# A change to a kernel

A Trainium2 kernel in raw Bass. Each change is traced through the code before it is run; then its result is given, and at the end why.

## The inputs

From the reference program:

~~~python
D_MODEL = 2048
BATCH = 1
SEQ = 256
DEPTH = 1
CHUNK = 64
Q_BLOCK = 128
MIX_WIDTH = D_MODEL
EPS = 1e-6
MLA_HEADS = 8
MLA_Q_LORA = 512
MLA_KV_LORA = 256
MLA_NOPE = 128
MLA_ROPE = 64
MLA_V = 128
ROPE_BASE = 10000.0
SB_HEADS = 8
SB_DIM = 64
FOX_HEADS = 8
FOX_DIM = 64
IN_SIZES = (MLA_Q_LORA, MLA_KV_LORA, MLA_ROPE, 3 * SB_HEADS * SB_DIM, 3 * FOX_HEADS * FOX_DIM, FOX_HEADS)
IN_WIDTH = MLA_Q_LORA + MLA_KV_LORA + MLA_ROPE + 3 * SB_HEADS * SB_DIM + 3 * FOX_HEADS * FOX_DIM + FOX_HEADS
OUT_SIZES = (MLA_HEADS * MLA_V, SB_HEADS * SB_DIM, FOX_HEADS * FOX_DIM)
D_FF = 4 * D_MODEL
kernel_name = 'hybrid_mla_stickbreak_fox_block'
_drawn_inputs = setup_inputs
def setup_inputs(seed: int = 0) -> dict:
    key = jax.random.key(seed)
    ks = jax.random.split(key, 20)
    n = jax.random.normal
    f32 = jnp.float32
    L, D = DEPTH, D_MODEL
    return {
        'x': n(ks[0], (BATCH, SEQ, D), f32),
        'c': n(ks[1], (BATCH, D), f32),
        'w_ada': n(ks[2], (L, D, 6 * D), f32) * (0.5 * D ** -0.5),
        'b_ada': n(ks[3], (L, 6 * D), f32) * 0.01,
        'norm_mix': 1.0 + 0.02 * n(ks[4], (L, D), f32),
        'w_in': n(ks[5], (L, D, IN_WIDTH), f32) * D ** -0.5,
        'q_norm': 1.0 + 0.02 * n(ks[6], (L, MLA_Q_LORA), f32),
        'w_uq': n(ks[7], (L, MLA_Q_LORA, MLA_HEADS * (MLA_NOPE + MLA_ROPE)), f32) * MLA_Q_LORA ** -0.5,
        'kv_norm': 1.0 + 0.02 * n(ks[8], (L, MLA_KV_LORA), f32),
        'w_ukv': n(ks[9], (L, MLA_KV_LORA, MLA_HEADS * (MLA_NOPE + MLA_V)), f32) * MLA_KV_LORA ** -0.5,
        'b_forget': 0.1 * n(ks[10], (L, FOX_HEADS), f32),
        'out_norm': 1.0 + 0.02 * n(ks[11], (L, MIX_WIDTH), f32),
        'w_out': n(ks[12], (L, MIX_WIDTH, D), f32) * MIX_WIDTH ** -0.5,
        'norm_ffn': 1.0 + 0.02 * n(ks[13], (L, D), f32),
        'w_ff1': n(ks[14], (L, D, D_FF), f32) * D ** -0.5,
        'w_ff2': n(ks[15], (L, D_FF, D), f32) * D_FF ** -0.5,
        'final_norm': 1.0 + 0.02 * n(ks[16], (D,), f32),
    }
def setup_inputs(seed=0):
    import zlib
    import numpy as np
    out = dict(_drawn_inputs(seed))
    spreads = {}
    factors = {'b_ada': 2.997,
     'norm_mix': 8.0,
     'q_norm': 8.0,
     'kv_norm': 8.0,
     'b_forget': 8.0,
     'out_norm': 21.845,
     'norm_ffn': 16.76,
     'final_norm': 24.563}
    for name, (base, spread) in spreads.items():
        noise = np.random.default_rng([zlib.crc32(name.encode()), seed]).standard_normal(out[name].shape)
        drawn = base * np.exp(spread * noise) if base else spread * noise
        out[name] = __import__('jax').numpy.asarray(drawn.astype(out[name].dtype))
    for name, factor in factors.items():
        out[name] = (out[name] * factor).astype(out[name].dtype)
    return out
~~~

## The kernel

This version passes the check below. Parts that the changes do not touch are left out, as marked.

~~~python
from contextlib import ExitStack
import numpy as np
import concourse.bass as bass
from concourse import mybir
P = 128
D, S, FF = 2048, 256, 8192
EPS = 1e-6
KT = D // P
H, QL, KVL, NOPE, ROPE, VD = 8, 512, 256, 128, 64, 128
DH = 64
CHUNK, ROPE_BASE = 64, 10000.0
MASKED = -1e30
BW = 512
UK = 2
UC = UK * BW
RING = 4
LAG = RING
AHEAD = LAG + RING
U_IN = 8 * (KT // UK)
U_UQ, U_UKV = 3 * (QL // P // UK), 4 * (KVL // P // UK)
U_LAT = U_UQ + U_UKV
LAT_ENDS = [1, 3, 5, 6, 7, 8, 9]
U_OUT = (D // BW) * (KT // UK)
HALF = FF // 2 // P
U_FF1 = (FF // 2 // BW) * (KT // UK)
U_FF2 = (D // BW) * (HALF // UK)
B_LAT = U_IN
B_OUT = B_LAT + U_LAT
B_FF = B_OUT + U_OUT
UNITS = B_FF + 2 * (U_FF1 + U_FF2)
ADA = 4
SH_A, SC_A, G_A, SH_M, SC_M, G_M = range(6)
QT = KT // 4
QC = KT
A_GA, A_SHM, A_SCM, A_GM, A_END = 64, 96, 128, 160, 192
def ada_of(a):
    pair, side, half = a // 4, a % 2, a % 4 // 2
    if a < A_GA:
        return (SC_A, SH_A)[side], pair, half
    return (G_A, SH_M, SC_M, G_M)[a // 32 - 2], pair % 8 * 2 + side, half
USE_XS = 0
USE_IN = 1
USE_LSTAT = 33
USE_LAT = 34
USE_ROT, USE_VM, USE_VS = 41, 42, 43
USE_OT = 44
USE_OUT = 46
USE_FFN = 50
USE_FF1A, USE_FF2A, USE_FF1B, USE_FF2B, USE_END = 51, 59, 63, 71, 75
READY = {use: n + 1 for n, use in enumerate((
    USE_XS, USE_LSTAT, USE_ROT, USE_VM, USE_VS, USE_OT, USE_OT + 1, USE_FFN, USE_END))}
R_MIX, R_CQ, R_CKV, R_O, R_FFN = 0, 8, 10, 11, 19
C_C, C_B, C_MIX, C_FFN, C_OUT, C_FIN, C_QN, C_KVN, C_BF, C_ONE = np.cumsum(
    [0, D // P, 6 * KT, KT, KT, KT, KT, QL // P, KVL // P, 1]).tolist()
C_END = C_ONE + P
K_ID, K_ROT, K_COS, K_SIN, K_FOX, K_SB, K_MLA, K_SEG, K_SEL = np.cumsum(
    [0, P, P, S, S, 3 * P, 3 * P, 3 * P, 3 * P]).tolist()
K_END = K_SEL + H
F32, F32R = mybir.dt.float32, mybir.dt.float32r
ALU, ACT, AX = mybir.AluOpType, mybir.ActivationFunctionType, mybir.AxisListType
SB, ML, FX, HEADS = 0, 1, 2, 3 * H
def kind(i):
    return i % 3
def place(i):
    return (0, 2, 1)[kind(i)] * H + i // 3
def width(i):
    return VD if kind(i) == ML else DH
def softmaxes(i):
    return i - (i + 2) // 3
SCORE, MASK, SOFT, STICK, WEIGH, TURN, COPY, MIX, READ, SUM = range(10)
STEPS = HEADS + SUM
ZM = WEIGH - MASK + 1
T_CQ, T_CKV, T_KR, T_F, T_SB, T_FX = 0, 4, 6, 7, 8, 20
def hybrid_block(nc, xt_in, cols_in, consts_in, w_ada, weights, c_row, out):
    ctx = ExitStack()
    with ctx:
        def sb(name, shape, dt=F32, at=ctx):
            return at.enter_context(nc.sbuf_tensor(name, shape, dt))
        def sem(name):
            return ctx.enter_context(nc.semaphore(name))
        raw = sb("raw", [P, RING, UK, BW])
        w_hi = sb("w_hi", [P, RING, UK, BW], F32R)
        w_lo = sb("w_lo", [P, RING, UK, BW], F32R)
        xT = sb("xT", [P, KT, S])
        ada = sb("ada", [P, ADA, D // 2])
        c_rep = sb("c_rep", [P, D])
        tmp = sb("tmp", [P, 4, S])
# ... lines 88 to 111 left out
        with ExitStack() as r:
            pT = sb("pT", [P, 32, S], F32, r)
            consts = sb("consts", [P, K_END], F32, r)
            v_mla = sb("v_mla", [P, 2, H * VD], F32, r)
            o_tok1 = sb("o_tok1", [P, D], F32, r)
            with ExitStack() as v:
                lat = sb("lat", [P, 6, 2, S], F32R, v)
            zm = sb("zm", [P, ZM, 3 * P], F32, r)
            el = sb("el", [P, 2, 3 * P], F32, r)
            stick = sb("stick", [P, 2, 3 * P], F32, r)
        act = sb("act", [P, HALF, 2, S], F32R)
        ssq = sb("ssq", [P, 4, S])
        sq = sb("sq", [P, 4, S])
        v_sb = pT[:, T_CQ:T_CQ + 4, :].rearrange("p a b -> p (a b)").rearrange("p (t n) -> p t n", t=2)
        v_fx = pT[:, T_SB + 8:T_SB + 12, :].rearrange("p a b -> p (a b)").rearrange("p (t n) -> p t n", t=2)
        o_tok = [o_tok0, o_tok1]
        rope_raw = tmp
        ones = cols[:, C_ONE:C_ONE + P]
        ident = consts[:, K_ID:K_ID + P]
        def scratch(t):
            return t[:, :, :].rearrange("p a b -> p (a b)")
        probs = [scratch(tmp)[:, i * 384:i * 384 + 384] for i in range(2)]
        probsT = [scratch(tmp2)[:, i * 384:i * 384 + 384] for i in range(2)]
        osq = [scratch(t)[:, 768:1024] for t in (tmp, tmp2)]
        ps = [ctx.enter_context(nc.psum_tensor(f"ps{i}", [P, 4, 512], F32)) for i in range(2)]
        ld_cols, ld_x, ld_const, ld_out = sem("ld_cols"), sem("ld_x"), sem("ld_const"), sem("ld_out")
        raw_full = [sem(f"raw_full{i}") for i in range(RING)]
        ada_full = [sem(f"ada_full{i}") for i in range(ADA)]
        hi_done = sem("hi_done")
        lo_done = sem("lo_done")
        unit_used = sem("unit_used")
        psum_ready = sem("psum_ready")
        psum_free = sem("psum_free")
        ada_done = sem("ada_done")
        silu_step = sem("silu_step")
        c_saved, c_spread = sem("c_saved"), sem("c_spread")
        one_added = sem("one_added")
        gain_ready = sem("gain_ready")
        zeroed = sem("zeroed")
        x_new = sem("x_new")
        sq_done = sem("sq_done")
        ssq_done = sem("ssq_done")
        mean_done, root_done, rstd_ready = sem("mean_done"), sem("root_done"), sem("rstd_ready")
        t_ready = sem("t_ready")
        op_hi, op_lo = sem("op_hi"), sem("op_lo")
        relu_done, relu2, squared = sem("relu_done"), sem("relu2"), sem("squared")
        act_hi, act_lo = sem("act_hi"), sem("act_lo")
        cq_summed = sem("cq_summed")
        part_done = sem("part_done")
        rope_term, rope_done = sem("rope_term"), sem("rope_done")
        v_copied = sem("v_copied")
        forget_step = sem("forget_step")
        neg_f_ready = sem("neg_f_ready")
        fox_filled = sem("fox_filled")
        fox_b_ready = sem("fox_b_ready")
        q_scaled = sem("q_scaled")
        scores_done = sem("scores_done")
        masked = sem("masked")
        max_done = sem("max_done")
        abs_done, exp_done, ln_done = sem("abs_done"), sem("exp_done"), sem("ln_done")
        softplus_done, stick_done, log_p_done = sem("softplus_done"), sem("stick_done"), sem("log_p_done")
        probs_ready, probs_turned, probs_copied = sem("probs_ready"), sem("probs_turned"), sem("probs_copied")
        out_ready = sem("out_ready")
        inverse_done = sem("inverse_done")
        out_read, out_squared, out_summed = sem("out_read"), sem("out_squared"), sem("out_summed")
        normed_vec, normed_pool = sem("normed_vec"), sem("normed_pool")
        result_ready = sem("result_ready")
        block = ctx.enter_context(nc.Block())
        def set_of(use):
            return ps[use % 2][:, 0:2, :].rearrange("p b (h t) -> p (b h) t", h=2)
        def scaled(n):
            return n - 8 if n >= R_FFN else n
        def head_col(i):
            return VD * (i // 3) if kind(i) == ML else H * VD + DH * place(i)
        @block.sync
        def _(sp):
            def load_unit(u):
                slot = u % RING
                if u >= RING:
                    sp.wait_ge(lo_done, u - RING + 1)
                sp.dma_start(raw[:, slot, :, :].rearrange("p k n -> p (k n)"),
                             weights[u, :, :]).then_inc(raw_full[slot], 16)
            def load_ada(a):
                slot = a % ADA
                if a >= ADA:
                    sp.wait_ge(ada_done, a - ADA + 1)
                sp.dma_start(ada[:, slot, :], w_ada[a, :, :]).then_inc(ada_full[slot], 16)
            sp.dma_start(cols[:, :], cols_in).then_inc(ld_cols, 16)
            load_ada(0)
            sp.dma_start(xT[:, :, :].rearrange("p k t -> p (k t)"), xt_in).then_inc(ld_x, 16)
            load_ada(1)
            load_ada(2)
            for a in range(3, ADA):
                load_ada(a)
            for u in range(RING):
                load_unit(u)
            for a in range(8):
                load_ada(a + ADA)
            load_unit(RING)
            load_unit(RING + 1)
            for a in range(8, 12):
                load_ada(a + ADA)
            load_unit(RING + 2)
            load_unit(RING + 3)
            for a in range(12, 16):
                load_ada(a + ADA)
            for q in range(4):
                if q == 3:
                    sp.dma_start(consts[:, :], consts_in).then_inc(ld_const, 16)
                for b in range(8):
                    load_unit(QC * q + AHEAD + 2 * b)
                    load_unit(QC * q + AHEAD + 2 * b + 1)
                    for a in range(2):
                        load_ada(16 * (q + 1) + 2 * b + a + ADA)
            loaded = AHEAD
            for n in range(7):
                for u in range(loaded, LAT_ENDS[n] + 1 + AHEAD):
                    load_unit(B_LAT + u)
                loaded = LAT_ENDS[n] + 1 + AHEAD
                for a in range(2):
                    load_ada(A_GA + 16 + 2 * n + a + ADA)
            for a in range(A_GA + 30, A_SCM):
                load_ada(a + ADA)
            for j in range(U_OUT):
                load_unit(B_OUT + AHEAD + j)
                load_ada(A_SCM + j + ADA)
            for j in range(UNITS - B_FF - AHEAD):
                load_unit(B_FF + AHEAD + j)
                if j % 2 == 1 and A_GM + j // 2 + ADA < A_END:
                    load_ada(A_GM + j // 2 + ADA)
            for j in range(4):
                sp.wait_ge(result_ready, 4 * j + 4)
                src = (tmp, tmp2, sq, ssq)[j]
                sp.dma_start(out[:, 4 * j * S:(4 * j + 4) * S], scratch(src)).then_inc(ld_out, 16)
            sp.wait_ge(ld_out, 64)
        @block.scalar
        def _(sc):
            def hi(u0, step, it, j):
                slot = (u0 + j) % RING
                sc.wait_ge(raw_full[slot], 16 * ((u0 + j) // RING + 1) + (16 * step // RING) * it)
                if u0 + j >= RING:
                    sc.wait_ge(unit_used, u0 + j - RING + 1 + step * it)
                sc.activation(w_hi[:, slot, :, :], raw[:, slot, :, :], ACT.Copy).then_inc(hi_done, 1)
            def square(blocks, it, blk, added):
                sc.wait_ge(x_new, 4 * blocks + 8 * it)
                sc.wait_ge(ssq_done, added)
                sc.activation(sq[:, :, :], xT[:, blk:blk + 4, :], ACT.Square).then_inc(sq_done, 1)
            def square_tiles(blocks, added):
                sc.wait_ge(ssq_done, added)
                for n in range(4):
                    sc.wait_ge(x_new, 4 * blocks - 3 + n)
                    sc.activation(sq[:, n, :], xT[:, KT - 4 + n, :], ACT.Square).then_inc(sq_done, 1)
            def root(n, halves=1):
                sc.wait_ge(mean_done, n)
                sc.activation(rstd[:, 0:halves, :], rstd[:, 0:halves, :], ACT.Sqrt).then_inc(root_done, 1)
            def operand_hi(n, dst, bias):
                sc.wait_ge(t_ready, scaled(n) + 1)
                t = tmp[:, 2 * (n % 2):2 * (n % 2) + 2, :]
                if bias is None:
                    sc.activation(dst[:, :, 0, :], t, ACT.Copy).then_inc(op_hi, 1)
                else:
                    sc.activation(dst[:, 0, 0, :], t[:, 0, :], ACT.Identity, bias=bias[:, 0:1])
                    sc.activation(dst[:, 1, 0, :], t[:, 1, :], ACT.Identity, bias=bias[:, 1:2]).then_inc(op_hi, 1)
            sc.wait_ge(ld_cols, 16)
            sc.activation(c_act[:, :], cols[:, C_C:C_C + KT], ACT.Exp, scale=-1.0).then_inc(silu_step, 1)
            sc.wait_ge(silu_step, 4)
            sc.dma_start(c_row.rearrange("(p j) -> p j", p=P), c_act[:, :]).then_inc(c_saved, 16)
            sc.wait_ge(c_saved, 16)
            sc.dma_start(c_rep[:, :], c_row.unsqueeze(0).to_broadcast([P, D])).then_inc(c_spread, 16)
            sc.wait_ge(ld_x, 16)
            for b in range(4):
                if b:
                    sc.wait_ge(ssq_done, b)
                sc.activation(sq[:, :, :], xT[:, 4 * b:4 * b + 4, :], ACT.Square).then_inc(sq_done, 1)
            for j in range(RING):
                hi(0, 0, 0, j)
            root(1)
            def mix_hi(j):
                sc.wait_ge(ada_done, 8 * j + 8)
                operand_hi(R_MIX + j, hT[:, 2 * j:2 * j + 2, :, :], mod[:, SH_A, 2 * j:2 * j + 2])
            mix_hi(0)
            mix_hi(1)
            for q in range(4):
                for b in range(8):
                    hi(QC * q + LAG, 0, 0, 2 * b)
                    hi(QC * q + LAG, 0, 0, 2 * b + 1)
                    if q < 3 and b == 4:
                        mix_hi(2 * q + 2)
                if q < 3:
                    mix_hi(2 * q + 3)
            sc.wait_ge(part_done, 32)
            for i, n in ((0, 4), (1, 2)):
                if i:
                    sc.wait_ge(cq_summed, 1)
                sc.activation(tmp2[:, 0:n, :], pT[:, T_CQ + 4 * i:T_CQ + 4 * i + n, :],
                              ACT.Square).then_inc(sq_done, 1)
            root(2, halves=2)
            for n in range(3):
                operand_hi(R_CQ + n, lat[:, 2 * n:2 * n + 2, :, :], None)
            fx = foxB[0:H, 0, :]
            fl = foxB[0:H, 1, :]
            sc.wait_ge(forget_step, 1)
            sc.activation(fl, fx, ACT.Abs).then_inc(forget_step, 1)
            sc.wait_ge(forget_step, 2)
            sc.activation(fl, fl, ACT.Exp, scale=-1.0).then_inc(forget_step, 1)
            sc.wait_ge(forget_step, 3)
            sc.activation(fl, fl, ACT.Ln, bias=cols[0:H, C_ONE:C_ONE + 1]).then_inc(forget_step, 1)
            sc.wait_ge(forget_step, 6)
            sc.activation(foxG[32:32 + H, :], foxA[0:H, :], ACT.Copy, scale=-1.0).then_inc(neg_f_ready, 1)
            for n, e in enumerate(LAT_ENDS):
                for u in range(LAG if n == 0 else LAT_ENDS[n - 1] + 1 + LAG, e + 1 + LAG):
                    hi(B_LAT, 0, 0, u)
            sc.wait_ge(psum_ready, READY[USE_VM])
            sc.activation(v_mla[:, 0, :], ps[USE_VM % 2][:, 0:2, :].rearrange("p a b -> p (a b)"),
# ... lines 326 to 328 left out
            def soft_parts(i):
                n = i // 3
                e = el[:, n % 2, :]
                sc.wait_ge(masked, i + 1)
                if n >= 2:
                    sc.wait_ge(stick_done, n - 1)
                sc.activation(e, zm[:, i % ZM, :], ACT.Abs).then_inc(abs_done, 1)
                sc.wait_ge(abs_done, n + 1)
                sc.activation(e, e, ACT.Exp, scale=-1.0).then_inc(exp_done, 1)
                sc.wait_ge(exp_done, n + 1)
                sc.activation(e, e, ACT.Ln, bias=cols[:, C_ONE:C_ONE + 1]).then_inc(ln_done, 1)
            def weights_of(i):
                p = probs[i % 2]
                if i >= 2:
                    sc.wait_ge(probs_turned, i - 1)
                if kind(i) == SB:
                    sc.wait_ge(log_p_done, i // 3 + 1)
                    sc.activation(p, zm[:, i % ZM, :], ACT.Exp).then_inc(probs_ready, 1)
                else:
                    sc.wait_ge(max_done, 2 * softmaxes(i) + 2)
                    sc.activation(p[:, 0:P], zm[:, i % ZM, 0:P], ACT.Exp, bias=mx[:, place(i), 0:1],
                                  accum_out=row[:, place(i), 0:1])
                    sc.activation(p[:, P:3 * P], zm[:, i % ZM, P:3 * P], ACT.Exp, bias=mx[:, place(i), 1:2],
                                  accum_out=row[:, place(i), 1:2]).then_inc(probs_ready, 1)
            def copy_pt(i):
                sc.wait_ge(probs_turned, i + 1)
                if i >= 2:
                    sc.wait_ge(out_ready, i - 1)
                sc.activation(probsT[i % 2], ps[0][:, 2 + i % 2, 0:3 * P], ACT.Copy).then_inc(probs_copied, 1)
            for t in range(STEPS):
                if 0 <= t - SOFT < HEADS and kind(t - SOFT) == SB:
                    soft_parts(t - SOFT)
                if 0 <= t - WEIGH < HEADS:
                    weights_of(t - WEIGH)
                if 0 <= t - COPY < HEADS:
                    copy_pt(t - COPY)
            sc.wait_ge(mean_done, 3)
            sc.activation(hss[:, :, :], hss[:, :, :], ACT.Sqrt).then_inc(root_done, 1)
            for j in range(8):
                use = USE_OT + j // 4
                if j % 4 == 0:
                    sc.wait_ge(psum_ready, READY[use])
                for k in range(2):
                    c = C_OUT + 2 * j + k
                    ins = sc.activation(hT[:, 2 * j + k, 0, :], ps[use % 2][:, j % 4, k * S:(k + 1) * S],
                                        ACT.Copy, scale=cols[:, c:c + 1])
                ins.then_inc(op_hi, 1)
            for b in range(4):
                for j in range(8):
                    hi(B_OUT + LAG, 0, 0, 8 * b + j)
                if b < 3:
                    square(b + 1, 0, 4 * b, 4 + b)
            square_tiles(4, 7)
            root(4)
            for j in range(8):
                if j == 0:
                    sc.wait_ge(ada_done, A_SCM)
                operand_hi(R_FFN + j, hT[:, 2 * j:2 * j + 2, :, :], mod[:, SH_M, 2 * j:2 * j + 2])
            for half in range(2):
                base = B_FF + half * (U_FF1 + U_FF2)
                use1 = (USE_FF1A, USE_FF1B)[half]
                for it in range(4):
                    for b in range(2):
                        for j in range(8):
                            hi(base + LAG, 16, it, 8 * b + j)
                        sc.wait_ge(unit_used, base + 8 * b + 8 + 16 * it)
                        sc.wait_ge(squared, 8 * half + b + 2 * it)
                        sc.activation(tmp[:, :, :], set_of(use1 + b + 2 * it), ACT.Relu).then_inc(relu_done, 1)
                        sc.wait_ge(relu2, 8 * half + b + 1 + 2 * it)
                        sc.activation(act[:, 4 * b + 8 * it:4 * b + 8 * it + 4, 0, :], tmp2[:, :, :],
                                      ACT.Copy).then_inc(act_hi, 1)
                def down(it, last=False):
                    for b in range(2):
                        for j in range(16):
                            if not (last and b == 1 and j >= 16 - LAG):
                                hi(base + U_FF1 + LAG, 32, it, 16 * b + j)
                        if last and b == 1:
                            square_tiles(12, 10)
                        elif half == 1:
                            square(8 + b + 1, it, 4 * b + 8 * it, 7 + b + 2 * it)
                if half == 0:
                    for it in range(2):
                        down(it)
                else:
                    down(0)
                    down(1, last=True)
            root(5)
        @block.gpsimd
        def _(gp):
            def add_squares(n):
                gp.wait_ge(sq_done, n)
                gp.tensor_tensor(ssq[:, :, :], ssq[:, :, :], sq[:, :, :], ALU.add).then_inc(ssq_done, 1)
            gp.memset(ssq[:, :, :], 0.0).then_inc(zeroed, 1)
            gp.wait_ge(zeroed, 1)
            for b in range(4):
                add_squares(b + 1)
            gp.wait_ge(part_done, 32)
            gp.memset(foxA[:, :], 0.0).then_inc(fox_filled, 1)
            gp.memset(foxG[:, :], 0.0).then_inc(fox_filled, 1)
            gp.wait_ge(fox_filled, 2)
            gp.memset(foxA[32:32 + H, :], 1.0).then_inc(fox_filled, 1)
            gp.wait_ge(fox_filled, 3)
            gp.memset(foxG[0:H, :], 1.0).then_inc(fox_filled, 1)
            gp.wait_ge(fox_filled, 4)
            def stick_weight(i):
                gp.wait_ge(stick_done, i // 3 + 1)
                z = zm[:, i % ZM, :]
                gp.tensor_tensor(z, z, stick[:, i // 3 % 2, :], ALU.subtract).then_inc(log_p_done, 1)
            def fox_operand(i):
                n = i // 3
                if n >= 2:
                    gp.wait_ge(scores_done, i - 5)
                gp.tensor_scalar(foxB[:, n % 2, :], foxG[:, :], consts[:, K_SEL + n:K_SEL + n + 1], None,
                                 ALU.mult).then_inc(fox_b_ready, 1)
            def out_square(i):
                d = width(i)
                gp.wait_ge(out_read, i + 1)
                if i >= 2:
                    gp.wait_ge(out_summed, i - 1)
                for q in range(2):
                    o = o_tok[q][:, head_col(i):head_col(i) + d]
                    ins = gp.tensor_tensor(osq[i % 2][:, q * d:q * d + d], o, o, ALU.mult)
                ins.then_inc(out_squared, 1)
            gp.wait_ge(neg_f_ready, 1)
            for t in range(STEPS):
                if t + 2 < HEADS and kind(t + 2) == FX:
                    fox_operand(t + 2)
                if 0 <= t - STICK < HEADS and kind(t - STICK) == SB:
                    stick_weight(t - STICK)
                if 0 <= t - READ < HEADS:
                    out_square(t - READ)
            gp.wait_ge(inverse_done, 2 * H + 1)
            o = o_tok[1][:, H * VD:].rearrange("p (h d) -> p h d", d=DH)
            gp.tensor_tensor(o, o, hss[:, 0:2 * H, 1].unsqueeze(2).to_broadcast([P, 2 * H, DH]),
                             ALU.mult).then_inc(normed_pool, 1)
            gp.memset(ssq[:, :, :], 0.0).then_inc(zeroed, 1)
            gp.wait_ge(zeroed, 2)
            for b in range(3):
                add_squares(6 + b + 1)
            gp.wait_ge(psum_ready, READY[USE_FFN])
            gp.memset(ssq[:, :, :], 0.0).then_inc(zeroed, 1)
            gp.wait_ge(zeroed, 3)
            for b in range(3):
                add_squares(13 + b + 1)
        @block.vector
        def _(ve):
            def lo(u):
                slot = u % RING
                ve.wait_ge(hi_done, u + 1)
                ve.tensor_tensor(w_lo[:, slot, :, :], raw[:, slot, :, :],
                                 w_hi[:, slot, :, :].bitcast(F32), ALU.subtract).then_inc(lo_done, 1)
            def ada_tile(a):
                slot = a % ADA
                g, kt, half = ada_of(a)
                first = half_sum[:, a % 2:a % 2 + 1] if half else (plus_one[:, kt:kt + 1] if g == SC_A else plus_one[:, KT + kt:KT + kt + 1] if g == SC_M
                         else cols[:, C_B + KT * g + kt:C_B + KT * g + kt + 1])
                ve.wait_ge(ada_full[slot], 16 * (a // ADA + 1))
                if a >= 2:
                    ve.wait_ge(ada_done, a - 1)
                ve.tensor_tensor_reduce(out=ada[:, slot, :], in0=ada[:, slot, :], scale=1.0, scalar=first,
                                        in1=c_rep[:, half * D // 2:(half + 1) * D // 2], op0=ALU.mult, op1=ALU.add,
                                        accum_out=mod[:, g, kt:kt + 1] if half else half_sum[:, a % 2:a % 2 + 1]
                                        ).then_inc(ada_done, 1)
            def mean(use, bank, half, width):
                return ve.tensor_scalar(rstd[:, half, :], ps[use % 2][:, bank, 0:S], 1.0 / width, EPS,
                                        ALU.mult, ALU.add)
            def invert(n, done, halves=1):
                ve.wait_ge(root_done, n)
                ve.reciprocal(rstd[:, 0:halves, :], rstd[:, 0:halves, :]).then_inc(rstd_ready, 1)
                ve.wait_ge(rstd_ready, done)
            def make_gain(g, c, k0, n, last):
                ve.wait_ge(ada_done, last + 1)
                ve.tensor_tensor(gain[:, k0:k0 + n], mod[:, g, k0:k0 + n], cols[:, c + k0:c + k0 + n],
                                 ALU.mult).then_inc(gain_ready, 1)
            def slot_of(n):
                return tmp[:, 2 * (n % 2):2 * (n % 2) + 2, :]
            def scaled_pair(n, src, g, half):
                if n >= 2:
                    ve.wait_ge(op_lo, n - 1)
                for k in range(2):
                    ins = ve.scalar_tensor_tensor(out=slot_of(n)[:, k, :], in0=src[:, k, :], scalar=g[:, k:k + 1],
                                                  in1=rstd[:, half, :], op0=ALU.mult, op1=ALU.mult)
                ins.then_inc(t_ready, 1)
            def operand_lo(n, dst, bias):
                ve.wait_ge(op_hi, n + 1)
                if bias is None:
                    ve.tensor_tensor(dst[:, :, 1, :], slot_of(n), dst[:, :, 0, :].bitcast(F32),
                                     ALU.subtract).then_inc(op_lo, 1)
                else:
                    for k in range(2):
                        ins = ve.scalar_tensor_tensor(out=dst[:, k, 1, :], in0=slot_of(n)[:, k, :],
                                                      scalar=bias[:, k:k + 1], in1=dst[:, k, 0, :].bitcast(F32),
                                                      op0=ALU.add, op1=ALU.subtract)
                    ins.then_inc(op_lo, 1)
            def norm_t(r0, j):
                scaled_pair(r0 + j, xT[:, 2 * j:2 * j + 2, :], gain[:, 2 * j:2 * j + 2], 0)
            def norm_lo(r0, shift, j):
                operand_lo(r0 + j, hT[:, 2 * j:2 * j + 2, :, :], mod[:, shift, 2 * j:2 * j + 2])
            def read_block(dst, use, used, add=False):
                ve.wait_ge(unit_used, used)
                if add:
                    return ve.tensor_tensor(dst, dst, set_of(use), ALU.add)
                return ve.tensor_copy(dst, set_of(use))
            def gate_block(use, used, step, blocks, blk, g, it):
                ve.wait_ge(unit_used, used + step * it)
                for n in range(4):
                    x = xT[:, blk + n, :]
                    ins = ve.scalar_tensor_tensor(out=x, in0=set_of(use)[:, n, :], scalar=mod[:, g, blk + n:blk + n + 1],
                                                  in1=x, op0=ALU.mult, op1=ALU.add).then_inc(x_new, 1)
                ve.wait_ge(x_new, 4 * blocks + 4 + 8 * it)
                ve.sem_inc(psum_free, 1)
            ve.sem_inc(psum_free, 1)
            ve.wait_ge(ld_cols, 16)
            for n, g in enumerate((SC_A, SC_M)):
                ve.tensor_scalar(plus_one[:, n * KT:(n + 1) * KT], cols[:, C_B + KT * g:C_B + KT * g + KT], 1.0, None,
                                 ALU.add).then_inc(one_added, 1)
            ve.wait_ge(silu_step, 1)
            den = small[:, 0:KT]
            ve.tensor_scalar(den, c_act[:, :], 1.0, None, ALU.add).then_inc(silu_step, 1)
            ve.wait_ge(silu_step, 2)
            ve.reciprocal(den, den).then_inc(silu_step, 1)
            ve.wait_ge(silu_step, 3)
# ... lines 551 to 553 left out
            def mix_gain(j):
                make_gain(SC_A, C_MIX, 2 * j, 2, 8 * j + 7)
                ve.wait_ge(gain_ready, j + 1)
# ... lines 557 to 579 left out
            for q in range(4):
                for b in range(8):
                    u = QC * q + 2 * b
                    lo(u + LAG)
                    lo(u + LAG + 1)
                    ada_tile(16 * (q + 1) + 2 * b)
                    ada_tile(16 * (q + 1) + 2 * b + 1)
                    if q < 3 and b == 4:
                        mix_gain(2 * q + 2)
                        norm_t(R_MIX, 2 * q + 2)
                    if q < 3 and b == 5:
                        norm_lo(R_MIX, SH_A, 2 * q + 2)
                    if q < 3 and b == 7:
                        mix_gain(2 * q + 3)
                        norm_t(R_MIX, 2 * q + 3)
# ... lines 595 to 598 left out
                    ve.sem_inc(psum_free, 1)
                    if q < 3 and b == 7:
                        norm_lo(R_MIX, SH_A, 2 * q + 3)
            ve.wait_ge(psum_ready, READY[USE_LSTAT])
# ... lines 603 to 623 left out
            ve.wait_ge(fox_filled, 2)
            ve.tensor_tensor_scan(foxA[0:H, :], consts[0:H, K_SEG:K_SEG + 1].to_broadcast([H, S]), fx, 0.0,
                                  ALU.mult, ALU.add).then_inc(forget_step, 1)
            dests = [q_nope[:, 0:4, :], q_nope[:, 4:8, :], rope_raw[:, :, :], k_nope[:, 0:4, :],
                     k_nope[:, 4:8, :], vT[:, 0:4, :], vT[:, 4:8, :]]
            for n, e in enumerate(LAT_ENDS):
                for u in range(LAG if n == 0 else LAT_ENDS[n - 1] + 1 + LAG, e + 1 + LAG):
                    lo(B_LAT + u)
                ada_tile(A_GA + 16 + 2 * n)
                ada_tile(A_GA + 16 + 2 * n + 1)
                read_block(dests[n], USE_LAT + n, B_LAT + e + 1).then_inc(psum_free, 1)
            ada_tile(A_GA + 30)
            ada_tile(A_GA + 31)
            ve.wait_ge(psum_free, USE_LAT + 8)
            cos, sin = consts[:, K_COS:K_COS + S], consts[:, K_SIN:K_SIN + S]
            cos4 = cos.unsqueeze(1).to_broadcast([P, 4, S])
            sin4 = sin.unsqueeze(1).to_broadcast([P, 4, S])
# ... lines 641 to 656 left out
            def masked_scores(i):
# ... lines 658 to 662 left out
                if kind(i) == ML:
                    ve.scalar_tensor_tensor(out=z, in0=s, scalar=(NOPE + ROPE) ** -0.5,
                                            in1=consts[:, K_MLA:K_MLA + 3 * P], op0=ALU.mult,
                                            op1=ALU.add).then_inc(masked, 1)
                else:
                    k = K_SB if kind(i) == SB else K_FOX
                    ve.tensor_tensor(z, s, consts[:, k:k + 3 * P], ALU.add).then_inc(masked, 1)
                if kind(i) != SB:
                    ve.wait_ge(masked, i + 1)
                    ve.tensor_reduce(mx[:, place(i), 0:1], z[:, 0:P], AX.X, ALU.max, negate=True).then_inc(max_done, 1)
                    ve.tensor_reduce(mx[:, place(i), 1:2], z[:, P:3 * P], AX.X, ALU.max, negate=True).then_inc(max_done, 1)
            def stick_sums(i):
                n = i // 3
                e, z, r = el[:, n % 2, :], zm[:, i % ZM, :], stick[:, n % 2, :]
                ve.wait_ge(ln_done, n + 1)
                ve.scalar_tensor_tensor(out=e, in0=z, scalar=0.0, in1=e, op0=ALU.max,
                                        op1=ALU.add).then_inc(softplus_done, 1)
                ve.wait_ge(softplus_done, n + 1)
                if n >= 2:
                    ve.wait_ge(log_p_done, n - 1)
                ve.tensor_tensor_scan(r[:, ::-1], consts[:, K_SEG:K_SEG + 3 * P][:, ::-1], e[:, ::-1], 0.0,
                                      ALU.mult, ALU.add).then_inc(stick_done, 1)
            def read_output(i):
# ... lines 686 to 697 left out
            def sum_squares(i):
                d = width(i)
                ve.wait_ge(out_squared, i + 1)
                ve.tensor_reduce(hss[:, place(i), :], osq[i % 2][:, 0:2 * d].rearrange("p (q d) -> p q d", q=2),
                                 AX.X, ALU.add).then_inc(out_summed, 1)
            for t in range(STEPS + 1):
                if 0 <= t - MASK < HEADS:
                    masked_scores(t - MASK)
                if 0 <= t - STICK < HEADS and kind(t - STICK) == SB:
                    stick_sums(t - STICK)
                if 0 <= t - READ < HEADS:
# ... lines 709 to 739 left out
            for b in range(4):
                for j in range(8 * b, 8 * b + 8):
                    lo(B_OUT + LAG + j)
                    ada_tile(A_SCM + j)
                gate_block(USE_OUT + b, B_OUT + 8 * b + 8, 0, b, 4 * b, G_A, 0)
            make_gain(SC_M, C_FFN, 0, KT, A_GM - 1)
            ve.wait_ge(gain_ready, 9)
            ve.wait_ge(psum_ready, READY[USE_FFN])
# ... lines 748 to 756 left out
            for half in range(2):
                base = B_FF + half * (U_FF1 + U_FF2)
                use1 = (USE_FF1A, USE_FF1B)[half]
                for it in range(8):
                    for j in range(8):
                        lo(base + LAG + 8 * it + j)
                        if half == 0 and j % 2 == 1:
                            ada_tile(A_GM + 4 * it + j // 2)
                    n = 8 * half + it + 1
                    ve.wait_ge(relu_done, n)
# ... lines 767 to 777 left out
                if half == 0:
                    ve.wait_ge(ada_done, A_END)
                def down(it, last=False):
                    for b in range(2):
                        for j in range(16):
                            if not (last and b == 1 and j >= 16 - LAG):
                                lo(base + U_FF1 + LAG + 32 * it + 16 * b + j)
                        gate_block(use2 + b + 2 * it, base + U_FF1 + 16 * b + 16, 32, 4 + 4 * half + b,
                                   4 * b + 8 * it, G_M, it)
# ... lines 787 to 800 left out
        def _(pe):
            def take(use):
                if use >= 1:
                    pe.wait_ge(psum_free, use)
            def unit(u, acc, rhs, kt0, ready, first, last):
                slot = u % RING
                pe.wait_ge(*ready)
                pe.wait_ge(hi_done, u + 1)
                for k in range(UK):
                    for n in range(4):
                        w = w_hi[:, slot, k, n * P:(n + 1) * P]
                        for half in range(2):
                            pe.matmul(acc[:, n, :], w, rhs[:, kt0 + k, half, :],
                                      start=first and k == 0 and n % 2 == 0 and half == 0, stop=False,
                                      skip_group_check=True)
                pe.wait_ge(lo_done, u + 1)
                for k in range(UK):
                    for n in range(4):
                        ins = pe.matmul(acc[:, n, :], w_lo[:, slot, k, n * P:(n + 1) * P], rhs[:, kt0 + k, 0, :],
                                        start=False, stop=last and k == UK - 1, skip_group_check=True)
                ins.then_inc(unit_used, 1)
            def product(u0, units, use, rhs, kt0, ready):
                take(use)
                for j in range(units):
                    unit(u0 + j, set_of(use), rhs, kt0 + UK * j, ready(j), j == 0, j == units - 1)
            def token_sums(use, bank, src, n):
                for k in range(n):
                    ins = pe.matmul(ps[use % 2][:, bank, 0:S], ones, src[:, k, :], start=(k == 0), stop=(k == n - 1))
                return ins
            def residual_sums(use, bank, added, squares):
                s = ps[use % 2][:, bank, 0:S]
                pe.wait_ge(ssq_done, added)
                for k in range(4):
                    pe.matmul(s, ones, ssq[:, k, :], start=(k == 0), stop=False)
                for k in range(4):
                    pe.wait_ge(sq_done, squares + k + 1)
                    ins = pe.matmul(s, ones, sq[:, k, :], start=False, stop=(k == 3))
                ins.then_inc(psum_ready, 1)
# ... lines 839 to 841 left out
            for q in range(4):
                for b in range(8):
                    product(QC * q + 2 * b, 2, USE_IN + 8 * q + b, hT, QT * q, lambda j: (op_lo, R_MIX + 2 * q + j + 1))
            take(USE_LSTAT)
            pe.wait_ge(sq_done, 5)
# ... lines 847 to 849 left out
            for n in range(3):
                product(B_LAT + 2 * n, 2, USE_LAT + n, lat, 0, lambda j: (op_lo, R_CQ + j + 1))
            for n in range(4):
                product(B_LAT + U_UQ + n, 1, USE_LAT + 3 + n, lat, 4, lambda j: (op_lo, R_CKV + 1))
            pe.wait_ge(ld_const, 16)
            take(USE_ROT)
            rotate = consts[:, K_ROT:K_ROT + P]
            for b in range(2):
                pe.matmul(ps[USE_ROT % 2][:, b, :], rotate, rope_raw[:, 2 * b:2 * b + 2, :], start=True, stop=True)
# ... lines 859 to 894 left out
            def transpose_p(i):
                pe.wait_ge(probs_ready, i + 1)
                if i >= 2:
                    pe.wait_ge(probs_copied, i - 1)
                for b in range(3):
                    ins = pe.transpose(ps[0][:, 2 + i % 2, b * P:(b + 1) * P], probs[i % 2][:, b * P:(b + 1) * P],
                                       ident)
                ins.then_inc(probs_turned, 1)
            def weigh_v(i):
                d, n = width(i), i // 3
                v = (v_sb, v_mla, v_fx)[kind(i)][:, :, n * d:(n + 1) * d]
                pe.wait_ge(probs_copied, i + 1)
                if i >= 2:
                    pe.wait_ge(out_read, i - 1)
                o, pt = ps[1][:, i % 2, :], probsT[i % 2]
                pe.matmul(o[:, 0:d], pt[:, 0:P], v[:, 0, :], start=True, stop=True)
                pe.matmul(o[:, d:2 * d], pt[:, P:2 * P], v[:, 0, :], start=True, stop=False)
                pe.matmul(o[:, d:2 * d], pt[:, 2 * P:3 * P], v[:, 1, :], start=False, stop=True).then_inc(out_ready, 1)
# ... lines 913 to 934 left out
            for b in range(4):
                product(B_OUT + 8 * b, 8, USE_OUT + b, hT, 0, lambda j: (op_lo, R_O + j + 1))
            take(USE_FFN)
            residual_sums(USE_FFN, 1, 7, 9)
            for half in range(2):
                base = B_FF + half * (U_FF1 + U_FF2)
                use1, use2 = ((USE_FF1A, USE_FF2A), (USE_FF1B, USE_FF2B))[half]
                for b in range(8):
# ... lines 943 to 947 left out
def feature_columns(v):
    return np.asarray(v).reshape(-1, P).T
# ... lines 950 to 970 left out
def units_of(w):
    k, n = w.shape
    return w.reshape(k // (UK * P), UK, P, n // BW, BW).transpose(3, 0, 2, 1, 4).reshape(-1, P, UC)
def kernel(x, c, w_ada, b_ada, norm_mix, w_in, q_norm, w_uq, kv_norm, w_ukv, b_forget,
# ... lines 975 to 992 left out
    weights = np.concatenate([units_of(w) for w in parts])
    ada = a(w_ada)[0].T.reshape(6, KT, P, D)
    ada = np.stack([ada[g, kt, :, half * (D // 2):(half + 1) * (D // 2)] for g, kt, half in map(ada_of, range(A_END))])
    cols = np.zeros((P, C_END), f32)
    for at, v in ((C_B, a(b_ada)[0]), (C_MIX, a(norm_mix)[0]), (C_FFN, a(norm_ffn)[0]),
# ... lines 998 to 1003 left out
    xt = a(x)[0].reshape(S, KT, P).transpose(2, 1, 0).reshape(P, -1)
    arrays = {"xt": xt, "cols": cols, "consts": shape_constants(), "ada": ada, "weights": weights}
    arrays = {n: np.ascontiguousarray(v) for n, v in arrays.items()}
    nc = bacc.Bacc("TRN2", target_bir_lowering=False, num_devices=1)
    aps = [nc.dram_tensor(f"in_{n}", v.shape, F32, kind="ExternalInput").ap() for n, v in arrays.items()]
    y = nc.dram_tensor("y", (P, KT * S), F32, kind="ExternalOutput").ap()
    c_row = nc.dram_tensor("c_row", (D,), F32, kind="Internal").ap()
# ... lines 1011 to 1015 left out
~~~

## The check

Each version is built for the chip and then run in the instruction-level simulator with its race detector on. The run must end, and the outputs must be finite and agree with the reference within bounds. A version can fail by a data race, a semaphore race, a deadlock, NaN or inf, wrong values, a read of memory that it has not written, or a refusal by the build. The simulator fills memory that was never written with NaN and refuses most reads of bytes that still belong to an earlier tile. The race detector takes semaphore waits and drains, with what follows from them, as order. Queue order serves between TensorE's matmuls and transposes, except in the row-tile case below; on another engine it does not order a compute instruction's write after an earlier compute instruction's read, whatever the distance. It also counts as data races, when nothing orders them, two engines on one PSUM bank and 32-partition quadrant, reads included; two matmuls from different row tiles of one tiling mode into one bank and quadrant; and two Pool instructions in which different Q7 cores both read or both write the same 16 partitions, the cores being counted from each operand's start partition. A wait on an engine's compute instruction covers its earlier compute instructions. Most reads of SBUF or PSUM bytes last written under another tensor's name are refused, padding included.

## Change 1, to the kernel above

~~~diff
--- before.py
+++ after.py
@@ -191,54 +191,13 @@
                     sp.wait_ge(lo_done, u - RING + 1)
                 sp.dma_start(raw[:, slot, :, :].rearrange("p k n -> p (k n)"),
                              weights[u, :, :]).then_inc(raw_full[slot], 16)
-            def load_ada(a):
-                slot = a % ADA
-                if a >= ADA:
-                    sp.wait_ge(ada_done, a - ADA + 1)
-                sp.dma_start(ada[:, slot, :], w_ada[a, :, :]).then_inc(ada_full[slot], 16)
             sp.dma_start(cols[:, :], cols_in).then_inc(ld_cols, 16)
-            load_ada(0)
             sp.dma_start(xT[:, :, :].rearrange("p k t -> p (k t)"), xt_in).then_inc(ld_x, 16)
-            load_ada(1)
-            load_ada(2)
-            for a in range(3, ADA):
-                load_ada(a)
-            for u in range(RING):
+            for u in range(B_LAT - 32 + AHEAD):
                 load_unit(u)
-            for a in range(8):
-                load_ada(a + ADA)
-            load_unit(RING)
-            load_unit(RING + 1)
-            for a in range(8, 12):
-                load_ada(a + ADA)
-            load_unit(RING + 2)
-            load_unit(RING + 3)
-            for a in range(12, 16):
-                load_ada(a + ADA)
-            for q in range(4):
-                if q == 3:
-                    sp.dma_start(consts[:, :], consts_in).then_inc(ld_const, 16)
-                for b in range(8):
-                    load_unit(QC * q + AHEAD + 2 * b)
-                    load_unit(QC * q + AHEAD + 2 * b + 1)
-                    for a in range(2):
-                        load_ada(16 * (q + 1) + 2 * b + a + ADA)
-            loaded = AHEAD
-            for n in range(7):
-                for u in range(loaded, LAT_ENDS[n] + 1 + AHEAD):
-                    load_unit(B_LAT + u)
-                loaded = LAT_ENDS[n] + 1 + AHEAD
-                for a in range(2):
-                    load_ada(A_GA + 16 + 2 * n + a + ADA)
-            for a in range(A_GA + 30, A_SCM):
-                load_ada(a + ADA)
-            for j in range(U_OUT):
-                load_unit(B_OUT + AHEAD + j)
-                load_ada(A_SCM + j + ADA)
-            for j in range(UNITS - B_FF - AHEAD):
-                load_unit(B_FF + AHEAD + j)
-                if j % 2 == 1 and A_GM + j // 2 + ADA < A_END:
-                    load_ada(A_GM + j // 2 + ADA)
+            sp.dma_start(consts[:, :], consts_in).then_inc(ld_const, 16)
+            for u in range(B_LAT - 32 + AHEAD, UNITS):
+                load_unit(u)
             for j in range(4):
                 sp.wait_ge(result_ready, 4 * j + 4)
                 src = (tmp, tmp2, sq, ssq)[j]
@@ -415,6 +374,13 @@
             root(5)
         @block.gpsimd
         def _(gp):
+            def load_ada(a):
+                slot = a % ADA
+                if a >= ADA:
+                    gp.wait_ge(ada_done, a - ADA + 1)
+                gp.dma_start(ada[:, slot, :], w_ada[a, :, :]).then_inc(ada_full[slot], 16)
+            for a in range(4):
+                load_ada(a)
             def add_squares(n):
                 gp.wait_ge(sq_done, n)
                 gp.tensor_tensor(ssq[:, :, :], ssq[:, :, :], sq[:, :, :], ALU.add).then_inc(ssq_done, 1)
@@ -422,6 +388,8 @@
             gp.wait_ge(zeroed, 1)
             for b in range(4):
                 add_squares(b + 1)
+            for a in range(4, 84):
+                load_ada(a)
             gp.wait_ge(part_done, 32)
             gp.memset(foxA[:, :], 0.0).then_inc(fox_filled, 1)
             gp.memset(foxG[:, :], 0.0).then_inc(fox_filled, 1)
@@ -450,7 +418,11 @@
                     ins = gp.tensor_tensor(osq[i % 2][:, q * d:q * d + d], o, o, ALU.mult)
                 ins.then_inc(out_squared, 1)
             gp.wait_ge(neg_f_ready, 1)
+            for a in range(84, 100):
+                load_ada(a)
             for t in range(STEPS):
+                if t >= 2 and 100 + t - 2 < 130:
+                    load_ada(100 + t - 2)
                 if t + 2 < HEADS and kind(t + 2) == FX:
                     fox_operand(t + 2)
                 if 0 <= t - STICK < HEADS and kind(t - STICK) == SB:
@@ -463,10 +435,17 @@
                              ALU.mult).then_inc(normed_pool, 1)
             gp.memset(ssq[:, :, :], 0.0).then_inc(zeroed, 1)
             gp.wait_ge(zeroed, 2)
-            for b in range(3):
-                add_squares(6 + b + 1)
+            for b in range(4):
+                for a in range(130 + 8 * b, 138 + 8 * b):
+                    load_ada(a)
+                if b < 3:
+                    add_squares(6 + b + 1)
+            load_ada(162)
+            load_ada(163)
             gp.wait_ge(psum_ready, READY[USE_FFN])
             gp.memset(ssq[:, :, :], 0.0).then_inc(zeroed, 1)
+            for a in range(164, A_END):
+                load_ada(a)
             gp.wait_ge(zeroed, 3)
             for b in range(3):
                 add_squares(13 + b + 1)
~~~

### Trace

1. Hunks in order.
 - Hunk 1, sync queue: `load_ada` is removed with all its calls. Units now load in order as 0..39, then `consts`, then 40..UNITS-1. It touches `raw`, `raw_full`, `lo_done`, `ld_const`.
 - Hunk 2, gpsimd: `load_ada` is defined there, with loads 0..3 before the first `memset` of `ssq`. It touches `ada`, `ada_full`, `ada_done`.
 - Hunk 3: loads 4..83 between the fourth `add_squares` and the `part_done` wait.
 - Hunk 4: loads 84..99 after `neg_f_ready`; one load per step, 100+t-2, from t=2.
 - Hunk 5: loads 130..161, eight before each of three `add_squares` and eight after them; then 162 and 163; then 164..191 after the third `ssq` memset.

2. Is every tile loaded exactly once and in order? The ranges are 0-3, 4-83, 84-99, 100-129, 130-161, 162, 163 and 164-191. In the step loop `100 + t - 2 < 130` gives t=2..31, and STEPS = 24+9 = 33, so t reaches 32 and all thirty are issued. A_END = 192 loads result, with none doubled. Slot a%4 receives its loads in order, so `16 * (a // ADA + 1)` in `ada_tile` still matches.

3. Slot reuse: load a overwrites slot a%4 after `gp.wait_ge(ada_done, a - ADA + 1)`. For a=4 that is 1, so tile 0 has completed. For a=191 it is 188, so tile 187 has completed. `ada_done` comes only from the Vector instruction that both reads and writes the slot. Tile a-4 itself waited for the full count of the previous DMA, so two DMAs never share `ada_full[slot]` in flight. This closes both the data and the semaphore question.

4. Is the new DMA legal? It copies HBM to SBUF, fp32 to fp32, with 128 partitions and 4096-byte rows. The Trainium skill's DMA page gives Pool the software descriptor path for plain copies, and all 16 engines post the increment, so 16 is the full count. Contention with two-port Vector modes costs only time. No new buffer is allocated.

5. The sync queue: could `consts` now arrive too early over live bytes? It is issued after unit 39, whose wait is `lo_done` 36, against before unit 56 earlier. Within the printed region, `pT` takes 32768 bytes and `consts` 9248, so it lies at offsets 32768..42016. `act`, 65536 bytes, covers that range, but is written only in the FFN. `ssq` starts at 65536, beyond `consts`. `lat`, `zm`, `el` and `stick` start at 58400 or later. Nothing printed writes these bytes early. Lines 88 to 111 are left out and cannot be checked for another overlay. PE waits on `ld_const` at its printed point, and an earlier load cannot make that wait fail.

6. The weight ring: `load_unit(u)` waits `lo_done >= u-3`, and lo(u-4) waited for hi(u-4), so both readers of `raw` are covered. Unit 40 after `consts` has the same wait as before. Removing the `ada_done` waits also removes an indirect order through `raw_full`. Could something have rested on it? Scalar reads of `mod` have direct waits, `ada_done, 8 * j + 8` and `ada_done, A_SCM`. `w_hi` reuse rests on `raw_full` and `unit_used`. Output DMAs wait on `result_ready`. No printed access needs the lost edge.

7. Start-up deadlock? Pool issues 0..3, then needs `sq_done` 1..4. Scalar's squares need `ld_x`, `c_spread` and, through `silu_step` 4, Vector's early steps; `ssq_done` comes from Pool itself. The printed silu steps use no `ada` tile. Tile 4 must wait for Pool to finish four additions, but those additions need no tile, so the chain ends.

8. Loads 4..83: the last waits `ada_done >= 80`. At q=3, b=7, Vector runs `ada_tile(78)` and `ada_tile(79)`, reaching 80. During those trips Vector, Scalar and PE need weights, tiles and `op_lo`, with no later Pool result in the printed part. `part_done` 32 is then reached and the fox memsets run. Vector waits for `fox_filled` 2 before its scan, after the q loop and before tile 80.

9. Is there a cycle around `neg_f_ready`? Tiles 80..83 are loaded. Tile 84 is consumed at n=2 of the LAT loop, and load 84 stands behind `neg_f_ready`. Scalar raises it after `forget_step` 6. The scan `tensor_tensor_scan(foxA...)` stands before the LAT loop, and Scalar's three activations supply steps 2 to 4; the remaining Vector step is in omitted lines ahead of that scan. Scalar does this before its LAT `hi` calls. So `neg_f_ready` needs no tile from 84 on. Load 99 waits 96, meaning tiles through 95; Vector runs `ada_tile(A_GA + 31)` = 95 before the heads. Pool then enters its loop.

10. Head loop: Pool's step t waits `ada_done >= 95+t`, so tile 94+t must be done: 96 at t=2, 108 at t=14, 125 at t=31. The calls for tiles 96..127 lie in omitted lines, so their placement is not seen. There are 32 tiles and 34 Vector steps.
 - With tile 96+t in Vector step t, Pool step t waits for Vector step t-2.
 - With the latest even placement, 94+t in step t, it waits for Vector step t itself.
 What Vector step t needs from Pool is older: `out_squared` for t-9 comes from Pool step t-1, the fox operand for score t-1 from Pool step t-3, and `log_p_done` for the stick two back from an earlier step still. The `probs_ready` chain for head t-5 needs Pool step t-2 at most. Neither placement makes a cycle. Forward supply also holds: tile 96+t is loaded at Pool step t-2.

11. Output phase: 130 and 131 wait for 127 and 128, after `inverse_done` 17.
 - b=0: 137 waits 134, while Vector's trip has tiles 128..135, all loaded by then. `add_squares(7)` follows, fed by `gate_block`.
 - b=1: 145 waits 142, with tiles 136..143 in the trip. Tile 138 needs Pool past `add_squares(7)`, whose source is the previous gate and Scalar's `square`, so there is no cycle.
 - b=3: load 154 follows `add_squares(9)`, which needs gate 2, before Vector's tile 152. Load 161 waits 158, and the trip reaches 160.
 Then 163 waits 160, exactly A_GM, before `READY[USE_FFN]`. PE's residual sum needs `ssq_done` 7, already given.

12. FFN: 164 waits 161 and 191 waits 188. Vector's tile 160 was loaded in b=3, and 187 falls in it=6 of half 0. Pool's next `add_squares(14)` serves half 1 only, while Scalar's half 0 never waits on `ssq_done`. Does moving loads between the memset and `wait_ge(zeroed, 3)` matter? The wait still precedes the addition. Because `memset` stands after the PSUM wait as before, PE's reads of `ssq` are complete.

13. Weighing: data order is closed by `ada_done` and `ada_full`, and the count is complete. The riskiest new access is the per-step load in the head loop, since a Pool wait on Vector there could close a cycle. The line `if t >= 2 and 100 + t - 2 < 130:` leaves the slack counted in step 10, though the tile calls are unseen. A deadlock there is the leading alternative. The forecast is that the version passes.

Verdict before the run: it passes the check (chance of passing: 86 in 100).

### Result

The version passed the check. It also gave the right result on a Trainium2 chip.

## Why change 1 passed

A near version deadlocked:

~~~text
DeadlockException: Deadlock detected!
simulate(): machine quiescent with 21 timeline(s) still parked — deadlock:
  core 0 I-1035: parked on SemWait { wait: SyncWait { sync_type: semaphore, id: 139, ant_name: Some("part_done"), wait_mode: sem_ge_imm, wait_value: Some(32), wait_reg: None }, receive_overhead_ns: 8 }
  core 0 I-192: parked on SemWait { wait: SyncWait { sync_type: semaphore, id: 113, ant_name: Some("lo_done"), wait_mode: sem_ge_imm, wait_value: Some(67), wait_reg: None }, receive_overhead_ns: 0 }
[cut]
~~~

From that version to this one:

~~~diff
--- before.py
+++ after.py
@@ -389,5 +389,5 @@
             for b in range(4):
                 add_squares(b + 1)
-            for a in range(4, 76):
+            for a in range(4, 84):
                 load_ada(a)
             gp.wait_ge(part_done, 32)
@@ -419,5 +419,5 @@
                 ins.then_inc(out_squared, 1)
             gp.wait_ge(neg_f_ready, 1)
-            for a in range(76, 100):
+            for a in range(84, 100):
                 load_ada(a)
             for t in range(STEPS):
~~~

The riskiest point is the Pool queue standing at `gp.wait_ge(part_done, 32)`, because every later tile load sits behind it. `for a in range(4, 84)` keeps it right. Vector's last q trip (q=3, b=7) runs tiles 78 and 79, and all 80 tiles that `part_done` depends on are issued before the wait. Load 83 needs only `ada_done` 80, which tile 79 supplies.

The near version stopped at `range(4, 76)`, so tile 76 was queued behind the `part_done` wait. Vector needs tile 76 at q=3, b=6, after `lo(64)` and `lo(65)`, which leave `lo_done` at 66. It then waits for `ada_full` and never reaches `lo(66)`.

The message agrees: one instruction (likely Scalar's, which has the same wait as Pool) is parked on `part_done` 32. Another (likely the sync queue's load of unit 70, since 70-4+1=67) is parked on `lo_done` 67. Queue order in the code, with the message, decides this.

Later, tiles 80 to 83 cover the first two latent trips. Loads from 84 on need `neg_f_ready`, whose printed sources come before tile 84.

The trace in hindsight. The forecast was right, and step 8 decided it by placing tiles 78 and 79 before `part_done` 32.

Step 7 is false where it says the squares need "`ld_x`, `c_spread`". Scalar waits on `c_saved` and `ld_x`, and only issues the DMA that raises `c_spread`. The conclusion stands.

Step 9 is false in "the remaining Vector step is in omitted lines". With three Scalar steps and the scan, two of the six increments, the first and fifth, are not printed.

Steps 5, 9 and 10 rested partly on left-out lines: the overlay, the forget steps and the placement of tiles 96 to 127. The pass settles these for the simulator, and the chip gave the right result. The final weighing put the main risk in the head loop; the near version failed earlier, at `part_done`.

To carry over. When loads move onto a queue that also waits for computed results, count for each such wait the last tile its producer consumes before signalling, and check that this tile's load is issued ahead of the wait.
